# A change to a kernel

A Trainium2 kernel in raw Bass. Each change is traced through the code before it is run; then its result is given, and at the end why.

## The inputs

From the reference program:

~~~python
D_MODEL = 1024
BATCH = 1
SEQ = 256
DEPTH = 2
GRID_W = 64
CTX_LEN = 256
N_MIXERS = 4
Q_BLOCK = 128
ROPE_BASE = 10000.0
EPS = 1e-6
ADA_CHUNKS = 6
RET_HEADS = 4
RET_DK = D_MODEL // RET_HEADS
RET_DV = 2 * RET_DK
RET_CHUNK = 128
DIFF_HEADS = 8
DIFF_DH = D_MODEL // (2 * DIFF_HEADS)
DIFF_DV = 2 * DIFF_DH
NA_HEADS = 16
NA_DH = D_MODEL // NA_HEADS
NA_WIN_H = 8
NA_WIN_W = 16
MLA_HEADS = 16
MLA_Q_RANK = 256
MLA_KV_RANK = 128
MLA_NOPE = 64
MLA_ROPE = 32
MLA_V = 64
MLA_QK = MLA_NOPE + MLA_ROPE
FFN_HIDDEN = -(-8 * D_MODEL // (3 * 256)) * 256
N_MIXERS_2 = 2
D_FF = 4 * D_MODEL
CONV_WIDTH = 31
CONV_DIM = D_MODEL
MLSTM_INNER = 2 * D_MODEL
MLSTM_HEADS = 4
MLSTM_HEAD_DIM = MLSTM_INNER // MLSTM_HEADS
QKV_CONV_WIDTH = 5
CHUNK = 128
N_A = (DEPTH + 1) // 2
N_B = DEPTH // 2
ALPHA = (2 * DEPTH) ** 0.25
BETA = (8 * DEPTH) ** -0.25
LN_EPS = 1e-5
_drawn_inputs = setup_inputs
def setup_inputs(seed=0):
    out = dict(first_inputs(seed))
    for name, value in second_inputs(seed + 1).items():
        if name != "x":
            out[name + "_2"] = value
    return out
def setup_inputs(seed=0):
    import zlib
    import numpy as np
    out = dict(_drawn_inputs(seed))
    spreads = {}
    factors = {'ret_norm_g': 8.0,
     'diff_q_norm_g': 8.0,
     'diff_k_norm_g': 8.0,
     'diff_lambda': 8.0,
     'diff_subln_g': 24.052,
     'ada_b_2': 2.995,
     'conv_b_pw1_2': 8.0,
     'conv_b_dw_2': 8.0,
     'conv_ln_g_2': 35.719,
     'conv_ln_b_2': 41.824,
     'conv_b_pw2_2': 22.635,
     'ml_b_conv_2': 8.0,
     'ml_b_o_2': 26.115,
     'ml_gn_g_2': 28.546,
     'ml_skip_2': 28.586}
    for name, (base, spread) in spreads.items():
        noise = np.random.default_rng([zlib.crc32(name.encode()), seed]).standard_normal(out[name].shape)
        drawn = base * np.exp(spread * noise) if base else spread * noise
        out[name] = __import__('jax').numpy.asarray(drawn.astype(out[name].dtype))
    for name, factor in factors.items():
        out[name] = (out[name] * factor).astype(out[name].dtype)
    return out
~~~

## The kernel

This version passes the check below. Parts that the changes do not touch are left out, as marked.

~~~python
import math
from contextlib import ExitStack
import numpy as np
import concourse.bass as bass
from concourse import mybir
P = 128
D = 1024
LAT = 256
CTX = 256
TOK = LAT + CTX
DC = D // P
GRID_W = 64
RET_HEADS, RET_DK, RET_DV = 4, 256, 512
DIFF_HEADS, DIFF_DH, DIFF_DV = 8, 64, 128
FFN = 2816
FFN_C = FFN // P
MLP_HALF_C = 16
# ... lines 18 to 26 left out
ML_INNER, ML_HEADS, ML_DH, ML_TAPS = 2048, 4, 512, 5
MLC = ML_INNER // P
# ... lines 29 to 32 left out
ALPHA = 4 ** 0.25
EPS, LN_EPS = 1e-6, 1e-5
ADA_TILES = 48
PHASES = [("ret_qk", 16), ("ret_v", 16), ("ret_g", 16), ("ret_out", 16), ("ffn0_in", 44), ("ffn0_out", 22),
# ... lines 37 to 41 left out
FIRST = {}
_n = 0
for _name, _count in PHASES:
    FIRST[_name] = _n
    _n += _count
N_TILES = _n
COUNT = dict(PHASES)
MLP_PARTS = ((("mlp0a_in", "mlp0a_out", 0), ("mlp0b_in", "mlp0b_out", MLP_HALF_C)),
# ... lines 50 to 56 stand in the diff
for _t in range(MLC):
    UP += ([("g", 26 + _t)] if _t < 6 else []) + [("z", _t)]
# ... lines 59 to 65 left out
SLOTS = 4
LOOKAHEAD = SLOTS - 1
# ... lines 68 to 79 left out
SHARED = {"conv_w_hi_done": ("decay_exp", RET_HEADS),
# ... lines 81 to 97 left out
          "c4_raw": ("d_exp", 32),
          "c4_hi": ("d_score", 32),
          "lat_sum": ("ada_first4", 32),
# ... lines 101 to 115 stand in the diff
          "cin_lo_done": ("att_done", 3 * RET_HEADS),
# ... lines 117 to 136 left out
def program(nc, weights, ada, c_rows_d, x_t, ctx2_t, vecs_d, consts_d, ret_rope_d, ret_decay_d, diff_tab_d, lam_d,
# ... lines 138 to 143 left out
    MUL, ADD, SUB, MAX, MIN = ALU.mult, ALU.add, ALU.subtract, ALU.max, ALU.min
    ctx = ExitStack()
    with ctx:
        base = (nc.sbuf_base + 31) // 32 * 32
        def at(name, shape, offset, dt=F32):
            return nc.alloc_sbuf_tensor_at(name, shape, dt, offset=base + offset)
        K = 1024
        RAW = at("w_raw", [P, SLOTS, 1024], 0)
        WHI = at("w_hi", [P, SLOTS, 1024], 16 * K, F32R)
        WLO = at("w_lo", [P, SLOTS, 1024], 32 * K, F32R)
        X = at("x_res", [P, DC, TOK], 48 * K)
        H_AT, ARENA, TMP_AT, CONST_AT = 64 * K, 96 * K, 192 * K, 202 * K
        HHI = at("h_hi", [P, DC, TOK], H_AT, F32R)
        HLO = at("h_lo", [P, DC, TOK], H_AT + 16 * K, F32R)
        TMP = at("tmp", [P, 2560], TMP_AT)
        IDENT = at("ident", [P, P], CONST_AT)
        ONES = at("ones", [P, P], CONST_AT + 512)
        MOD = at("mod", [P, 4 * 2 * ADA_TILES], CONST_AT + 1024)
        VECS = at("vecs", [P, N_VEC], CONST_AT + 1024 + 1536)
        FUSE_AT = CONST_AT + 1024 + 1536 + 4 * ((N_VEC + 7) // 8 * 8)
        FUSE = at("fuse", [P, 6 * DC], FUSE_AT)
        CELL = at("cell", [P, 2], FUSE_AT + 6 * DC * 4)
# ... lines 166 to 185 left out
        RSTAT = at("ret_stat", [P, 32], H_AT + 30 * K)
# ... lines 187 to 210 left out
        DCOL = at("diff_col", [P, 256], ARENA + 88 * K)
# ... lines 212 to 222 left out
        def conv_rows(T, p, first, n=GRID_W):
            return T[:, p % CONV_RING, :].rearrange("p (r w) -> p r w", w=CONV_PITCH)[:, :, first:first + n]
        MHI = at("mlp_hi", [P, MLP_HALF_C, TOK], ARENA, F32R)
# ... lines 226 to 237 stand in the diff
        MV = at("ml_v", [P, 4, 2048], H_AT)
        BO = at("ml_b_o", [P, 4096], ARENA + 64 * K)
        MOG = at("ml_o_grp", [P, 2, 2, 1024], ARENA + 80 * K)
        XCL = at("ml_xc_lat", [P, MLC, LAT], ARENA + 64 * K)
# ... lines 242 to 245 left out
        MH = at("ml_h", [P, 2, 2048], ARENA + 32 * K)
# ... lines 247 to 257 left out
        MYHI = at("ml_y_hi", [P, MLC, LAT], ARENA, F32R)
        MYLO = at("ml_y_lo", [P, MLC, LAT], ARENA + 16 * K, F32R)
# ... lines 260 to 275 left out
        PS = [ctx.enter_context(nc.psum_tensor(f"bank{i}", [P, 512], F32)) for i in range(8)]
        sems = {}
        def S(name):
            held = SHARED[name][0] if name in SHARED else name
            if held not in sems:
                sems[held] = ctx.enter_context(nc.semaphore(held))
            return sems[held]
        def N(name, n):
            return (SHARED[name][1] if name in SHARED else 0) + n
        raw_full = [S(f"raw_full{s}") for s in range(SLOTS)]
        ada_full = [S(f"ada_full{s}") for s in range(2)]
        def vec(name, c=0, n=1):
            return VECS[:, VEC[name] + c:VEC[name] + c + n]
        def mod(layer, chunk, c, stream):
            a = layer * 2 * ADA_TILES + (chunk * DC + c) * 2 + stream
            return MOD[:, a:a + 1]
        STREAMS = ((0, slice(0, LAT)), (1, slice(LAT, TOK)))
# ... lines 293 to 312 left out
        def bank_ready(eng, ph, o, group=0):
# ... lines 314 to 317 left out
                eng.wait_ge(S("tile_done"), FIRST[ph] + COUNT[ph] // groups * (group + 1))
# ... lines 319 to 325 left out
        DO_TURNS = ((4, (0,)), (5, (1,)), (6, (2, 3)), (7, (4, 5)), (4, (6, 7)))
        block = ctx.enter_context(nc.Block())
# ... lines 328 to 396 left out
            sp.wait_ge(S("tile_done"), FIRST["ffn0_out"])
# ... lines 398 to 421 left out
        def _(pool):
# ... lines 423 to 438 left out
            pool.wait_ge(S("tile_done"), FIRST["ret_g"] + COUNT["ret_g"])
            pool.dma_start(RET_MASK[:, :, :], ret_decay_d[:, 2:4, :]).then_inc(S("mask_in"), 16)
            pool.wait_ge(S("tile_done"), FIRST["ffn0_out"] + COUNT["ffn0_out"])
# ... lines 442 to 452 left out
            pool.wait_ge(S("tile_done"), FIRST["ffn1_out"] + COUNT["ffn1_out"])
# ... lines 454 to 480 left out
            pool.wait_ge(S("tile_done"), FIRST["ml_q"] + COUNT["ml_q"])
# ... lines 482 to 494 left out
            pool.dma_start(XCL[:, :, :], xc_spill).then_inc(S("xcl_back"), 16)
            pool.wait_ge(S("ml_scores_done"), ML_HEADS)
            pool.dma_start(MZ2[:, :, :], z_spill).then_inc(S("z_back"), 16)
            for c in range(MLC):
                pool.wait_ge(S("ml_y_hi"), c + 1)
                pool.tensor_tensor(MYLO[:, c, :], tmp(c % 4, LAT), MYHI[:, c, :].bitcast(F32), SUB)\
# ... lines 501 to 506 stand in the diff
            mm = nc.tensor.matmul
            def split_mm(out, lhs, rhs, start, stop):
                mm(out, lhs[0], rhs[0], start=start, stop=False)
                mm(out, lhs[0], rhs[1], start=False, stop=False)
                return mm(out, lhs[1], rhs[0], start=False, stop=stop)
            def w(slot, a, n):
                return WHI[:, slot, a:a + n], WLO[:, slot, a:a + n]
            def half_rows(g0, banks, m, j, between):
                for s in range(LOOKAHEAD):
                    pe.wait_ge(S("w_lo_done"), g0 + s + 1)
# ... lines 517 to 528 left out
                            last.then_inc(S("tile_done"), 1)
            def half_cols(ph, hi, lo, ready, ready_base, bank_left, j, tail, steps):
                g0, n = FIRST[ph], COUNT[ph]
                for k in range(n - tail):
                    slot = (g0 + k) % SLOTS
# ... lines 534 to 542 left out
                    last.then_inc(S("tile_done"), 1)
# ... lines 544 to 560 left out
                        last.then_inc(S("tile_done"), tail)
# ... lines 562 to 581 left out
            def ln_steps(i, j, xbase):
# ... lines 583 to 589 left out
                if i == DC - 1:
                    for n in range(DC - 3, DC):
                        lat_square_sum(n, 1, j)
                    for c in range(DC):
                        pe.wait_ge(S("x_upd"), xbase + c + 1)
                        last = mm(PS[3][:, L_COLS], ONES[:, :], X[:, c, C_COLS], start=c == 0, stop=c == DC - 1)
                    last.then_inc(S("ln_sum_done"), 1)
            def ln_between(k, q):
# ... lines 598 to 604 stand in the diff
                def tile(t, i, s):
                    slot, bank = (g0 + s) % SLOTS, s % 8
                    pe.wait_ge(S("w_lo_done"), t + (g0 + 1))
# ... lines 608 to 615 stand in the diff
                    last.then_inc(S("tile_done"), 1)
                for s in range(LOOKAHEAD):
                    if half is None:
                        pe.wait_ge(S("w_lo_done"), g0 + s + 1)
                    pe.wait_ge(S(free[s % kinds]), granted + s // kinds + 1)
                if upd0 is not None:
                    pe.wait_ge(S("x_upd"), upd0 + LOOKAHEAD)
# ... lines 623 to 630 left out
                            last.then_inc(S("tile_done"), 1)
# ... lines 632 to 640 left out
            def gemm_cols(ph, T, hi, lo, ready, ready_base, bank_left=None):
# ... lines 642 to 653 left out
                    last.then_inc(S("tile_done"), 1)
# ... lines 655 to 668 left out
                    last.then_inc(S("tile_done"), 1)
            def square_sums(q, T, bank):
                for c in range(DC):
                    pe.wait_ge(S("sq_done"), q * DC + c + 1)
                    mm(PS[bank][:, 0:T], ONES[:, :], tmp(3 + c % 2, T), start=c == 0, stop=c == DC - 1)\
                        .then_inc(S("sq_used"), 1)
            def feature_sums(z, T, ready, ready_base, bank):
                for c in range(DC):
                    pe.wait_ge(S(ready), ready_base + c + 1)
                    last = mm(PS[bank][:, 0:T], ONES[:, :], z[:, c, 0:T], start=c == 0, stop=c == DC - 1)
                last.then_inc(S("ln_sum_done"), 1)
# ... lines 680 to 774 left out
                    last.then_inc(S("tile_done"), 1)
# ... lines 776 to 862 left out
                    last.then_inc(S("tile_done"), 1)
# ... lines 864 to 895 left out
                last.then_inc(S("tile_done"), 1)
# ... lines 897 to 921 left out
                        last.then_inc(S("tile_done"), 1)
# ... lines 923 to 933 left out
                conv_feature_sum(c)
# ... lines 935 to 953 stand in the diff
                        pe.wait_ge(S("w_lo_done"), g0 + n_half * half + s + 1)
                        if half == 0:
                            pe.wait_ge(S("mlp_free"), free0 + 2 * s + 2)
# ... lines 957 to 996 stand in the diff
                        out_tokens(done + COUNT[ph_in] - 8, before + 8)
                    elif n:
                        half_cols(ph_out, mhi, mlo, "mlp_free", before + 8, relu_left, 3, 2,
                                  lambda i: ln_steps(i, 3, xbase + 16))
                    else:
                        gemm_cols(ph_out, T, mhi, mlo, "mlp_free", before + 8, relu_left)
# ... lines 1003 to 1016 left out
            for n in range(LOOKAHEAD, COUNT["up"]):
                kind, t = UP[n]
                slot = (g0 + n) % SLOTS
                pe.wait_ge(S("w_lo_done"), g0 + n + 1)
                if kind == "g":
                    jc, ih = t // 2, t % 2
                    for half in range(2):
                        bank = PS[4 + 2 * ih + half]
# ... lines 1025 to 1037 left out
                last.then_inc(S("tile_done"), 1)
# ... lines 1039 to 1094 left out
                    last.then_inc(S("tile_done"), 1)
# ... lines 1096 to 1118 left out
                    last.then_inc(S("tile_done"), 1)
# ... lines 1120 to 1157 left out
            for h in range(ML_HEADS):
# ... lines 1159 to 1168 left out
                for n, (d, t, keys) in enumerate(parts):
# ... lines 1170 to 1172 left out
                    for i, j in enumerate(keys):
                        last = mm(PS[6 + n % 2][:, :], MPT(h, d)[:, j, t * P:(t + 1) * P],
                                  MV2[:, j, 512 * h:512 * (h + 1)], start=i == 0, stop=i == len(keys) - 1)
# ... lines 1176 to 1191 stand in the diff
            def f(out, in_, func, **kw):
                return nc.scalar.activation(out, in_, func, **kw)
            own = Chain(act, S("act_own"))
            def hi(n, slot, first=False):
                act.wait_ge(raw_full[slot], raw_full_value(n, slot))
                if not first:
                    act.wait_ge(S("tile_done"), n - LOOKAHEAD)
                f(WHI[:, slot, :], RAW[:, slot, :], ACT.Copy).then_inc(S("w_hi_done"), 1)
            def hi_ahead(ph, t, s):
                n0 = FIRST[ph] + LOOKAHEAD
                hi(t + n0, (n0 + s) % SLOTS, first=isinstance(t, int) and t + n0 < SLOTS)
            def weights_only(ph, less=0):
                tiles(act, COUNT[ph] - less, SLOTS, lambda t, i, s: hi_ahead(ph, t, s))
# ... lines 1205 to 1209 left out
            def squares(q, T, z, ready, ready_base, bank=0):
                for c in range(DC):
                    act.wait_ge(S(ready), ready_base + c + 1)
                    if c >= 2:
                        act.wait_ge(S("sq_used"), q * DC + c - 1)
                    f(tmp(3 + c % 2, T), z[:, c, 0:T], ACT.Square).then_inc(S("sq_done"), 1)
                f(CELL[:, 1:2], ONES[:, 0:1], ACT.Sqrt)
                std(q, T, bank, 1 if bank else 0)
            def h_hi(m, T, shift):
                for c in range(DC):
                    act.wait_ge(S("raw_done"), m * DC + c + 1)
                    for st, cols in STREAMS[:T // LAT]:
                        last = f(HHI[:, c, cols], hbuf(c)[:, cols], ACT.Identity, bias=shift(c, st))
                    last.then_inc(S("h_hi_done"), 1)
# ... lines 1224 to 1283 left out
            def fused_shift(c, st):
                return FUSE[:, 2 * DC + 2 * c + st:2 * DC + 2 * c + st + 1]
# ... lines 1286 to 1323 left out
                act.wait_ge(S("tile_done"), t + (FIRST["ret_g"] + 1))
# ... lines 1325 to 1371 left out
                        act.wait_ge(S("tile_done"), t + (FIRST[ph] + 1))
# ... lines 1373 to 1393 left out
                act.wait_ge(S("tile_done"), FIRST["diff_qk"] + t + 1)
# ... lines 1395 to 1465 left out
                    act.wait_ge(S("tile_done"), FIRST["pw1"] + t + 1)
# ... lines 1467 to 1478 left out
            for c in range(DC):
# ... lines 1480 to 1483 left out
                f(HHI[:, c, :], tmp(c % 2), ACT.Copy).then_inc(S("cz_hi_done"), 1)
            weights_only("pw2", 1)
# ... lines 1486 to 1497 stand in the diff
                    def tile(t, i, s):
                        hi_ahead(ph, t, s)
                        act.wait_ge(S("tile_done"), t + (FIRST[ph] + 1))
                        act.wait_ge(S("mlp_free"), t + (before + 7))
                        f(tmp(3 + s % 2, T), PS[s][:, 0:T], ACT.Relu).then_inc(S("m_relu_done"), 1)
                        act.wait_ge(S("m_relu_done"), t + (done + 1))
# ... lines 1504 to 1528 left out
                    act.wait_ge(S("tile_done"), FIRST["up"] + n + 1)
                    f(XMHI[:, t, :], PS[t % 4][:, :], ACT.Copy).then_inc(S("up_hi_done"), 1)
                elif kind == "z":
                    act.wait_ge(S("tile_done"), FIRST["up"] + n + 1)
# ... lines 1533 to 1565 left out
            act.wait_ge(S("tile_done"), FIRST["ml_k"])
# ... lines 1567 to 1604 left out
            last.then_inc(S("exp_m_done"), 1)
# ... lines 1606 to 1621 stand in the diff
            V = nc.vector
            own = Chain(dve, S("dve_own"))
            def lo(n, slot):
                dve.wait_ge(S("w_hi_done"), n + 1)
                V.tensor_tensor(WLO[:, slot, :], RAW[:, slot, :], WHI[:, slot, :].bitcast(F32), SUB)\
                    .then_inc(S("w_lo_done"), 1)
# ... lines 1628 to 1650 left out
            def weights_only(ph, n_ada=0, g0=0, area=None, less=0):
                def both(t, i, s):
                    lo_ahead(ph, t, s)
                    ada_tile(t, i, s, SLOTS, g0, area)
                tiles(dve, n_ada, SLOTS, both)
                tiles(dve, COUNT[ph] - less - n_ada, SLOTS, lambda t, i, s: lo_ahead(ph, t + n_ada, s + n_ada))
# ... lines 1657 to 1690 left out
            def residual(ph, T, layer, gate, x0):
                for o in range(DC):
                    bank_ready(dve, ph, o)
                    for st, cols in streams(T):
                        last = V.scalar_tensor_tensor(X[:, o, cols], PS[o][:, cols], mod(layer, gate, o, st),
                                                      X[:, o, cols], MUL, ADD)
                    last.then_inc(S("x_upd"), 1)
                dve.wait_ge(S("x_upd"), x0 + DC)
# ... lines 1699 to 1703 left out
                        dve.wait_ge(S("tile_done"), FIRST[ph] + COUNT[ph] - tail)
# ... lines 1705 to 1719 left out
                    dve.wait_ge(S("tile_done"), FIRST[ph] + COUNT[ph])
# ... lines 1721 to 1797 left out
                    V.tensor_tensor(X[:, c, C_COLS], X[:, c, C_COLS], tmp(2)[:, C_COLS], SUB).then_inc(S("z_centered"), 1)
# ... lines 1799 to 1810 left out
                    V.tensor_tensor(z[:, c, 0:T], z[:, c, 0:T], tmp(2, T), SUB).then_inc(S("z_centered"), 1)
# ... lines 1812 to 1814 left out
                V.scalar_tensor_tensor(a, x, -1.0, x, MUL, MAX).then_inc(S("ls_abs"), 1)
# ... lines 1816 to 1860 left out
                dve.wait_ge(S("tile_done"), FIRST["ret_qk"] + t + 1)
# ... lines 1862 to 1960 left out
                        dve.wait_ge(S("tile_done"), t + (FIRST[ph] + t0 + 1))
# ... lines 1962 to 2151 left out
                dve.wait_ge(S("tile_done"), FIRST["pw1"] + t + 1)
# ... lines 2153 to 2183 left out
            def norm_gains(g, b, j, layer, first):
                a = layer * 2 * ADA_TILES
                sc, sh = (MOD[:, a + 2 * DC * k:a + 2 * DC * (k + 1)] for k in (first + 1, first))
                gain, bias = vec(g, 8 * j, DC), vec(b, 8 * j, DC)
                f_gain, f_bias = FUSE[:, 0:2 * DC], FUSE[:, 2 * DC:4 * DC]
                a_gain, a_bias = FUSE[:, 4 * DC:5 * DC], FUSE[:, 5 * DC:6 * DC]
                for st in range(2):
                    V.tensor_tensor(f_gain[:, st::2], sc[:, st::2], gain, MUL)
                    V.tensor_tensor(f_bias[:, st::2], sc[:, st::2], bias, MUL)
                V.tensor_scalar(a_gain, gain, ALPHA, None, MUL)
                own(V.tensor_scalar(a_bias, bias, ALPHA, None, MUL))
                own(V.tensor_tensor(f_bias, f_bias, sh, ADD))
            for c in range(DC):
                for st, cols in STREAMS:
                    g = mod(2, 2, c, st)
                    own(V.tensor_tensor(FUSE[:, 0:1], vec("b_pw2", c), g, MUL))
                    last = V.tensor_scalar(X[:, c, cols], X[:, c, cols], ALPHA, FUSE[:, 0:1], MUL, ADD)
# ... lines 2201 to 2229 stand in the diff
                        tok_centered(t, half)
# ... lines 2231 to 2236 stand in the diff
                    return f_gain[:, 2 * c + st:2 * c + st + 1]
                def bias_of(c, st):
                    return f_bias[:, 2 * c + st:2 * c + st + 1]
                if half is not None:
                    ph, n, gate = half
                    ln_halves(ph, q, m, n, ln, 2, gate, gain_of, bias_of)
                    return
                layer_norm(ln, q, T, X)
                modulate(m, T, gain_of, bias_of)
            def keep_x(c, T):
                own(V.tensor_tensor(X[:, c, 0:T], X[:, c, 0:T], tmp(2, T), MUL))
                a_gain, a_bias = FUSE[:, 4 * DC:5 * DC], FUSE[:, 5 * DC:6 * DC]
                own(V.tensor_scalar(X[:, c, 0:T], X[:, c, 0:T], a_gain[:, c:c + 1], a_bias[:, c:c + 1], MUL, ADD))
            def weights_and_keep(ph, T, n_ada=0, g0=0, area=None):
                for t in range(COUNT[ph]):
# ... lines 2252 to 2254 left out
                    if 4 <= t < 4 + DC:
                        keep_x(t - 4, T)
# ... lines 2257 to 2264 stand in the diff
                        lo_ahead(ph, t, s)
# ... lines 2266 to 2268 left out
                        dve.wait_ge(S("m_relu_done"), t + (done + 1))
# ... lines 2270 to 2278 left out
                    elif j == 0:
# ... lines 2280 to 2285 left out
                        norm_gains("ln2_g", "ln2_b", 0, 3, 0)
# ... lines 2287 to 2307 stand in the diff
                    norm_modulate(ln + 1, q + 1, 6, T, (ph_out, 3, 5))
# ... lines 2309 to 2327 left out
            dve.wait_ge(S("tile_done"), FIRST["up"] + COUNT["up"])
# ... lines 2329 to 2512 left out
            for h in range(ML_HEADS):
                z, r = MH[:, 1, 512 * h:512 * (h + 1)], ML_HEADS + h
# ... lines 2515 to 2536 stand in the diff
    pos = np.arange(LAT)
# ... lines 2538 to 2540 left out
def _constants():
# ... lines 2542 to 2558 left out
    block = (p[:, None] // DIFF_DH == p[None, :] // DIFF_DH).astype(f32)
# ... lines 2560 to 2574 left out
    return np.stack([a, b], axis=1).reshape(-1, P, 1024)
def _cols(w):
    k, n = w.shape
    return w.reshape(k // P, P, n // 1024, 1024).transpose(2, 0, 1, 3).reshape(-1, P, 1024)
def _col_halves(w):
    return w.reshape(-1, 2, P, 2, 512).transpose(3, 0, 2, 1, 4).reshape(-1, P, 1024)
# ... lines 2581 to 2583 left out
    return np.stack([kinds[kind][t] for kind, t in UP])
def _chunks(v):
    return v.reshape(-1, P).T
def kernel(**inputs):
# ... lines 2588 to 2594 left out
    def mlp(j):
        w1 = _rows(a["mlp_w1_2"][j])
        if j:
            return [w1, _col_halves(a["mlp_w2_2"][j])]
        w2 = _cols(a["mlp_w2_2"][j])
        return [w1[:16], w2[:16], w1[16:], w2[16:]]
    ret, diff, pw1 = a["ret_w_in"][0], a["diff_w_in"][0], a["conv_w_pw1_2"][0]
    up = a["ml_w_up_2"][0]
    diff_rows = _rows(diff[:, :2048])
    parts = [_rows(ret[:, :2048]), _cols(ret[:, 2048:4096]), _rows(ret[:, 4096:]), _cols(a["ret_w_out"][0]),
# ... lines 2605 to 2611 stand in the diff
                                                                 a["ada_w_2"][0], a["ada_w_2"][1])])
# ... lines 2613 to 2653 left out
    assert vecs.shape == (P, N_VEC)
# ... lines 2655 to 2661 stand in the diff
              "w_gate": w_gate, "sel": sel, "ln_rows": ln_rows}
# ... lines 2663 to 2671 left out
~~~

## The check

Each version is built for the chip and then run in the instruction-level simulator with its race detector on. The run must end, and the outputs must be finite and agree with the reference within bounds. A version can fail by a data race, a semaphore race, a deadlock, NaN or inf, wrong values, a read of memory that it has not written, or a refusal by the build. The simulator fills memory that was never written with NaN and refuses most reads of bytes that still belong to an earlier tile.

## Change 1, to the kernel above

~~~diff
--- before.py
+++ after.py
@@ -50,7 +50,7 @@
              (("mlp1_in", "mlp1_out", 2 * MLP_HALF_C),))
 BANK_PHASES = [("ret_v", 2, 8), ("ret_out", 1, 8), ("ffn0_out", 1, 8), ("diff_v", 1, 8), ("diff_out", 1, 8),
                ("ffn1_out", 1, 8), ("pw2", 1, 8), ("mlp0a_out", 1, 8), ("mlp0b_out", 1, 8), ("ml_v", 2, 8),
-               ("ml_o", 4, 4), ("ml_k", 2, 8), ("ml_q", 2, 8), ("down", 1, 8)]
+               ("ml_o", 4, 4), ("ml_k", 2, 8), ("ml_q", 2, 8)]
 UP = [("x", 0), ("x", 1), ("x", 2)]
 for _t in range(3, MLC):
     UP += [("g", 2 * (_t - 3)), ("g", 2 * (_t - 3) + 1), ("x", _t)]
@@ -101,15 +101,24 @@
           "lat_centered": ("ada_first5", 32),
           "x_part": ("ada_first6", 32),
           "ctx_bank": ("ada_first7", 32),
-          "g2_diag": ("d_max", 32),
-          "g2_rows": ("d_p", 16),
-          "g2_copied": ("d_pt", 16),
+          "g_diag": ("d_max", 32),
+          "f1_raw": ("d_max", 33),
+          "g_rows": ("d_p", 16),
+          "g_copied": ("d_pt", 16),
           "x_turned": ("d_tr", 16),
-          "y_tok": ("d_pv", 16),
-          "tok_var": ("do_hi_done", 5),
-          "tok_std": ("ls_abs", 2),
+          "zn_turned": ("d_tr", 17),
+          "down_tok": ("d_pv", 16),
+          "y_tok": ("d_pv", 17),
+          "down_var": ("do_hi_done", 5),
+          "tok_var": ("do_hi_done", 7),
+          "down_std": ("ls_abs", 2),
+          "tok_std": ("ls_abs", 4),
           "tok_out": ("ls_u", 2),
-          "x_kept": ("ls_ln", 2),
+          "down_nmr": ("ls_ln", 2),
+          "zn_act": ("ls_exp", 2),
+          "zn_dve": ("d_exp", 40),
+          "f0_hi": ("d_p", 20),
+          "f1_hi": ("d_score", 40),
           "ln_rows_in": ("tri_in", 16),
           "conv_w_lo_done": ("decay_used", RET_HEADS),
           "cin_hi_done": ("on_done", 4 * RET_HEADS),
@@ -226,12 +235,20 @@
         MLO = at("mlp_lo", [P, MLP_HALF_C, TOK], ARENA + 32 * K, F32R)
         MHI1 = at("mlp1_hi", [P, 2 * MLP_HALF_C, LAT], ARENA, F32R)
         MLO1 = at("mlp1_lo", [P, 2 * MLP_HALF_C, LAT], ARENA + 32 * K, F32R)
-        LNROWS = at("ln_rows", [P, 2, 1024], ARENA + 64 * K)
-        G2ROW = at("g2_row", [P, 2, 512], ARENA + 72 * K)
-        ZTOK = at("z_tok", [P, 2, 2, 512], ARENA + 76 * K)
-        G2DIAG = at("g2_diag", [P, DC, P], ARENA + 84 * K)
-        ZSTAT = at("z_stat", [P, 2, 12], ARENA + 88 * K)
-        ZCOL = at("z_col", [P, 2, 4], ARENA + 89 * K)
+        ZD = at("z_down", [P, 2, 2, 512], ARENA + 64 * K)
+        LNROWS = at("ln_rows", [P, 4, 1024], ARENA + 72 * K)
+        ZTOK = at("z_tok", [P, 2, 2, 512], ARENA + 88 * K)
+        GDIAG = at("g_diag", [P, 2 * DC, P], H_AT + 16 * K)
+        SPARE = at("h_spare", [P, DC, TOK], H_AT)
+        ZCOLS = at("z_cols", [P, 64], H_AT + 31 * K)
+        ZSTAT = ZCOLS[:, 0:24].rearrange("p (t n) -> p t n", t=2)
+        ZCOL = ZCOLS[:, 32:40].rearrange("p (t n) -> p t n", t=2)
+        def gate_row(g, half):
+            a = (4, 0)[g] + 2 * half
+            return SPARE[:, a:a + 2, LAT:TOK]
+        def halves(T):
+            return T.rearrange("p (a n) -> p a n", a=2)
+        FRAW = [TMP[:, 1024 * t:1024 * (t + 1)].rearrange("p (c n) -> p c n", c=DC) for t in range(2)]
         XMHI = at("xm_hi", [P, MLC, TOK], ARENA, F32R)
         XMLO = at("xm_lo", [P, MLC, TOK], ARENA + 32 * K, F32R)
         MZ = at("ml_z", [P, MLC, LAT], ARENA + 64 * K)
@@ -501,6 +518,12 @@
                     .then_inc(S("ml_y_lo"), 1)
             pool.wait_ge(S("ml_y_raw"), MLC)
             pool.dma_start(LNROWS[:, :, :], ln_rows_d).then_inc(S("ln_rows_in"), 16)
+            for t in range(1, LOOKAHEAD):
+                n = FIRST["mlp1_in"] + t
+                pool.wait_ge(S("w_lo_done"), n)
+                pool.wait_ge(S("w_hi_done"), n + 1)
+                pool.tensor_tensor(WLO[:, n % SLOTS, :], RAW[:, n % SLOTS, :], WHI[:, n % SLOTS, :].bitcast(F32), SUB)\
+                    .then_inc(S("w_lo_done"), 1)
             relu_lo(1, LAT)
         @block.tensor
         def _(pe):
@@ -598,7 +621,7 @@
                 if 1 <= k < 5:
                     for i in (2 * k - 2, 2 * k - 1):
                         ctx_square_sum(q, i)
-            def gemm_rows(ph, T, m, free, body=8, granted=0, upd0=None, half=None, bank_left=None):
+            def gemm_rows(ph, T, m, free, body=8, granted=0, upd0=None, half=None):
                 g0, kinds = FIRST[ph], len(free)
                 for name in free:
                     pe.sem_inc(S(name), 8 // kinds)
@@ -608,8 +631,6 @@
                     pe.wait_ge(S(free[s % kinds]), i * (body // kinds) + (granted + s // kinds + 1))
                     if upd0 is not None and isinstance(t, int) and t < 8:
                         pe.wait_ge(S("x_upd"), upd0 + t + 1)
-                    if bank_left is not None and isinstance(t, int) and t < 8:
-                        bank_left(t)
                     for k in range(DC):
                         last = split_mm(PS[bank][:, 0:T], w(slot, k * P, P), (HHI[:, k, 0:T], HLO[:, k, 0:T]),
                                         k == 0, k == DC - 1)
@@ -935,19 +956,19 @@
             square_sums(4, TOK, 7)
             pe.wait_ge(S("std_done"), 5)
             half_cols("pw2", HHI, HLO, "cz_lo_done", 0, None, 2, 2, lambda i: ln_steps(i, 2, 32))
-            def g2_rows_left(t):
-                if t >= 6:
-                    pe.wait_ge(S("g2_copied"), N("g2_copied", t - 5))
+            def tok_block(ph, hi, lo, half, s, t, stop):
+                n_half = COUNT[ph] // 2
+                slot = (FIRST[ph] + n_half * half + s) % SLOTS
+                tok = slice(t * P, (t + 1) * P)
+                for kk in range(2):
+                    k = 2 * s + kk
+                    last = split_mm(PS[2 * t + half][:, :], (hi[:, k, tok], lo[:, k, tok]),
+                                    w(slot, 512 * kk, 512), k == 0, stop and kk == 1)
+                return last
             def out_tokens(relu0, free0):
                 g0, n_half = FIRST["mlp1_out"], MLP_HALF_C
-                def block(half, s, t, start, stop):
-                    slot = (g0 + n_half * half + s) % SLOTS
-                    tok = slice(t * P, (t + 1) * P)
-                    for kk in range(2):
-                        k = 2 * s + kk
-                        last = split_mm(PS[2 * t + half][:, :], (MHI1[:, k, tok], MLO1[:, k, tok]),
-                                        w(slot, 512 * kk, 512), start and kk == 0, stop and kk == 1)
-                    return last
+                def block(half, s, t):
+                    return tok_block("mlp1_out", MHI1, MLO1, half, s, t, s == n_half - 1)
                 for half in range(2):
                     tail = 0 if half == 0 else LOOKAHEAD
                     for s in range(n_half - tail):
@@ -957,40 +978,32 @@
                         for t in range(2):
                             if s == 0:
                                 pe.wait_ge(S("m_relu_done"), relu0 + 2 * t + half + 1)
-                            last = block(half, s, t, s == 0, s == n_half - 1)
-                            if s == n_half - 1 and t == 0:
-                                last.then_inc(S("y_tok"), 1)
+                            last = block(half, s, t)
                         last.then_inc(S("tile_done"), 1)
-                    if half == 0:
-                        pe.wait_ge(S("x_kept"), N("x_kept", 1))
-                        pe.wait_ge(S("m_relu_done"), relu0 + 8)
-                        for t in range(2):
-                            for c in range(DC):
-                                last = nc.tensor.transpose(PS[4 + 2 * t + c // 4][:, c % 4 * P:(c % 4 + 1) * P],
-                                                           X[:, c, t * P:(t + 1) * P], IDENT[:, :])
-                        last.then_inc(S("x_turned"), 1)
                 for s in range(n_half - LOOKAHEAD, n_half):
                     pe.wait_ge(S("w_lo_done"), g0 + n_half + s + 1)
-                    last = block(1, s, 0, False, s == n_half - 1)
+                    last = block(1, s, 0)
                 last.then_inc(S("y_tok"), 1)
                 for s in range(n_half - LOOKAHEAD, n_half):
-                    last = block(1, s, 1, False, s == n_half - 1)
+                    last = block(1, s, 1)
                 last.then_inc(S("y_tok"), 1)
+            def turn_normed():
+                for t in range(2):
+                    pe.wait_ge(S("zn_dve"), N("zn_dve", t + 1))
+                    pe.wait_ge(S("zn_act"), N("zn_act", t + 1))
+                    for c in range(DC):
+                        last = nc.tensor.transpose(PS[4 + 2 * t + c // 4][:, c % 4 * P:(c % 4 + 1) * P],
+                                                   ZD[:, t, c // 4, c % 4 * P:(c % 4 + 1) * P], IDENT[:, :])
+                        if c % 4 == 3:
+                            last.then_inc(S("zn_turned"), 1)
             def mlp(j, T, q, m, xbase):
                 if j:
-                    feature_sums(X, T, "x_upd", xbase, 0)
-                    square_sums(q, T, 1)
-                    pe.wait_ge(S("g2_diag"), N("g2_diag", 1))
-                    for half in range(2):
-                        mm(PS[6 + half][:, :], ONES[:, :], G2DIAG[:, 4 * half:4 * half + 4, :]
-                           .rearrange("p c n -> p (c n)"), start=True, stop=True).then_inc(S("g2_rows"), 1)
-                    pe.wait_ge(S("std_done"), q + 1)
+                    turn_normed()
                 mhi, mlo = (MHI, MLO) if j == 0 else (MHI1, MLO1)
                 for n, (ph_in, ph_out, done) in enumerate(MLP_PARTS[j]):
                     before = done + 8 * (2 * j + n)
                     gemm_rows(ph_in, T, m, ["mlp_free"], granted=before, upd0=xbase + 8 if n else None,
-                              half=None if j or n else (2, lambda k: ln_between(k, q)),
-                              bank_left=g2_rows_left if j else None)
+                              half=None if j or n else (2, lambda k: ln_between(k, q)))
                     def relu_left(o, n=done + COUNT[ph_in] - 8):
                         pe.wait_ge(S("m_relu_done"), n + o + 1)
                     if j:
@@ -1176,16 +1189,51 @@
                     last.then_inc(S("ml_num"), 1)
                 if h + 2 < ML_HEADS:
                     ml_scores(h + 2)
-            pe.wait_ge(S("hn_done"), 8)
-            for f in range(MLC):
+            pe.wait_ge(S("g_diag"), N("g_diag", 1))
+            for n, bank in enumerate((0, 2, 1, 3)):
+                mm(PS[bank][:, :], ONES[:, :], GDIAG[:, 4 * n:4 * n + 4, :].rearrange("p c n -> p (c n)"),
+                   start=True, stop=True).then_inc(S("g_rows"), 1)
+            def turn_h(f):
                 if f >= 4:
                     pe.wait_ge(S("ml_y_done"), f - 3)
                 for t in range(2):
-                    last = nc.tensor.transpose(PS[f % 4][:, t * P:(t + 1) * P], MH[:, t, f * P:(f + 1) * P],
+                    last = nc.tensor.transpose(PS[4 + f % 4][:, t * P:(t + 1) * P], MH[:, t, f * P:(f + 1) * P],
                                                IDENT[:, :])
                 last.then_inc(S("hn_tr"), 1)
-            pe.wait_ge(S("ml_y_done"), 16)
-            gemm_cols("down", LAT, MYHI, MYLO, "ml_y_lo", 0)
+            g0, n_half = FIRST["down"], MLC // 2
+            def down_block(half, s, t):
+                return tok_block("down", MYHI, MYLO, half, s, t, s == n_half - 1)
+            pe.wait_ge(S("hn_done"), 8)
+            for f in range(4):
+                turn_h(f)
+            for s in range(n_half):
+                for f in range(4 + 2 * s, min(6 + 2 * s, MLC)):
+                    turn_h(f)
+                pe.wait_ge(S("w_lo_done"), g0 + s + 1)
+                pe.wait_ge(S("ml_y_lo"), 2 * s + 2)
+                for t in range(2):
+                    if s == 0:
+                        pe.wait_ge(S("g_copied"), N("g_copied", t + 1))
+                    last = down_block(0, s, t)
+                last.then_inc(S("tile_done"), 1)
+            pe.wait_ge(S("ml_y_done"), MLC)
+            for t in range(2):
+                for c in range(DC):
+                    last = nc.tensor.transpose(PS[4 + 2 * t + c // 4][:, c % 4 * P:(c % 4 + 1) * P],
+                                               X[:, c, t * P:(t + 1) * P], IDENT[:, :])
+            last.then_inc(S("x_turned"), 1)
+            pe.wait_ge(S("g_copied"), N("g_copied", 4))
+            for s in range(n_half - LOOKAHEAD):
+                pe.wait_ge(S("w_lo_done"), g0 + n_half + s + 1)
+                for t in range(2):
+                    last = down_block(1, s, t)
+                last.then_inc(S("tile_done"), 1)
+            for s in range(n_half - LOOKAHEAD, n_half):
+                pe.wait_ge(S("w_lo_done"), g0 + n_half + s + 1)
+                last = down_block(1, s, 0)
+            last.then_inc(S("down_tok"), 1)
+            for s in range(n_half - LOOKAHEAD, n_half):
+                down_block(1, s, 1).then_inc(S("tile_done"), 1)
             mlp(1, LAT, 7, 7, 32 + 8 + 16)
         @block.scalar
         def _(act):
@@ -1486,12 +1534,6 @@
             def mlp(j, T, q, m, ln):
                 if j == 0:
                     ln_halves("pw2", q, m, 2, ln, fused_shift)
-                else:
-                    squares(q, T, X, "z_centered", ln * DC, 1)
-                    h_hi(m, T, fused_shift)
-                    for half in range(2):
-                        act.wait_ge(S("g2_rows"), N("g2_rows", half + 1))
-                        f(G2ROW[:, half, :], PS[6 + half][:, :], ACT.Copy).then_inc(S("g2_copied"), 1)
                 mhi = MHI if j == 0 else MHI1
                 for n, (ph, ph_out, done) in enumerate(MLP_PARTS[j]):
                     before = done + 8 * (2 * j + n)
@@ -1606,16 +1648,65 @@
             for h in range(1, ML_HEADS):
                 for d in range(2):
                     ml_exps(h, d)
+            act.wait_ge(S("ml_scores_done"), ML_HEADS)
+            for g in range(2):
+                for c in range(DC):
+                    last = f(GDIAG[:, DC * g + c, :], IDENT[:, :], ACT.Copy, scale=mod(3, (2, 5)[g], c, 0))
+            last.then_inc(S("g_diag"), 1)
+            f(CELL[:, 1:2], ONES[:, 0:1], ACT.Sqrt)
             act.wait_ge(S("ret_var"), 17)
             f(GN_VAR, GN_VAR, ACT.Sqrt).then_inc(S("ret_std"), 1)
             act.wait_ge(S("ret_nmr"), 17)
             for h in range(ML_HEADS):
                 z = MH[:, 0, 512 * h:512 * (h + 1)]
                 f(z, z, ACT.Identity, scale=GN_RSTD[:, h:h + 1], bias=GN_NMR[:, h:h + 1]).then_inc(S("hn_done"), 1)
-            for c in range(MLC):
+            def copy_gate_row(n):
+                act.wait_ge(S("g_rows"), N("g_rows", n + 1))
+                f(gate_row(n // 2, n % 2), halves(PS[(0, 2, 1, 3)[n]][:, :]), ACT.Copy).then_inc(S("g_copied"), 1)
+            def y_hi(c):
                 act.wait_ge(S("ml_y_raw"), c + 1)
                 f(MYHI[:, c, :], tmp(c % 4, LAT), ACT.Copy).then_inc(S("ml_y_hi"), 1)
-            weights_only("down")
+            for n in range(2):
+                copy_gate_row(n)
+            for c in range(6):
+                y_hi(c)
+            for n in range(2, 4):
+                copy_gate_row(n)
+            for t in range(COUNT["down"] - 2):
+                hi_ahead("down", t, t)
+                if t < 5:
+                    y_hi(6 + 2 * t)
+                    y_hi(7 + 2 * t)
+            def down_root(t):
+                act.wait_ge(S("down_var"), N("down_var", t + 1))
+                f(ZCOL[:, t, 2:3], ZCOL[:, t, 1:2], ACT.Sqrt, bias=vec("eps", 1)).then_inc(S("down_std"), 1)
+            def down_normed(t):
+                act.wait_ge(S("down_nmr"), N("down_nmr", t + 1))
+                f(ZD[:, t, 1, :], ZD[:, t, 1, :], ACT.Identity, scale=ZCOL[:, t, 3:4], bias=ZCOL[:, t, 0:1])\
+                    .then_inc(S("zn_act"), 1)
+            def fused_gain(c):
+                return FUSE[:, 2 * c:2 * c + 1]
+            def turned(t, c):
+                return PS[4 + 2 * t + c // 4][:, c % 4 * P:(c % 4 + 1) * P]
+            def first_features(g):
+                act.wait_ge(S("zn_turned"), N("zn_turned", g // 2 + 1))
+                for c in (2 * g, 2 * g + 1):
+                    f(FRAW[0][:, c, :], turned(0, c), ACT.Identity, scale=fused_gain(c), bias=fused_shift(c, 0))
+                    last = f(HHI[:, c, 0:P], turned(0, c), ACT.Identity, scale=fused_gain(c), bias=fused_shift(c, 0))
+                last.then_inc(S("f0_hi"), 1)
+            hi_ahead("down", 14, 14)
+            down_root(0)
+            down_normed(0)
+            hi_ahead("down", 15, 15)
+            for g in range(2):
+                first_features(g)
+            down_root(1)
+            first_features(2)
+            down_normed(1)
+            first_features(3)
+            for g in range(4):
+                act.wait_ge(S("f1_raw"), N("f1_raw", g + 1))
+                f(HHI[:, 2 * g:2 * g + 2, P:LAT], FRAW[1][:, 2 * g:2 * g + 2, :], ACT.Copy).then_inc(S("f1_hi"), 1)
             mlp(1, LAT, 7, 7, 3)
         @block.vector
         def _(dve):
@@ -2201,29 +2292,31 @@
                     own(last)
             norm_gains("ln1_g", "ln1_b", 0, 2, 3)
             weights_only("pw2", less=2)
-            def tok_sum(t, half):
-                z = ZTOK[:, t, half, :]
-                own(V.tensor_tensor(z, PS[2 * t + half][:, :], G2ROW[:, half, :], MUL))
-                own(V.tensor_tensor(z, z, PS[4 + 2 * t + half][:, :], ADD))
-            def tok_stats(t, half):
-                own(V.bn_stats(ZSTAT[:, t, 6 * half:6 * half + 6], ZTOK[:, t, half, :]))
+            def tok_sum(z, g, t, half, rest):
+                z = z[:, t, half, :]
+                own(V.tensor_tensor(halves(z), halves(PS[2 * t + half][:, :]), gate_row(g, half), MUL))
+                own(V.tensor_tensor(z, z, rest, ADD))
+            def tok_stats(z, t, half):
+                own(V.bn_stats(ZSTAT[:, t, 6 * half:6 * half + 6], z[:, t, half, :]))
+            def turned(t, half):
+                return PS[4 + 2 * t + half][:, :]
             def tok_var(t):
                 V.bn_aggr(ZCOL[:, t, 0:2], ZSTAT[:, t, :]).then_inc(S("tok_var"), 1)
             def tok_centered(t, half):
                 z = ZTOK[:, t, half, :]
-                V.scalar_tensor_tensor(z, z, ZCOL[:, t, 0:1], LNROWS[:, 0, 512 * half:512 * half + 512], SUB, MUL)
+                V.scalar_tensor_tensor(z, z, ZCOL[:, t, 0:1], LNROWS[:, 2, 512 * half:512 * half + 512], SUB, MUL)
             def tok_out(t, half):
                 z = ZTOK[:, t, half, :]
-                V.scalar_tensor_tensor(z, z, ZCOL[:, t, 3:4], LNROWS[:, 1, 512 * half:512 * half + 512], MUL, ADD)\
+                V.scalar_tensor_tensor(z, z, ZCOL[:, t, 3:4], LNROWS[:, 3, 512 * half:512 * half + 512], MUL, ADD)\
                     .then_inc(S("tok_out"), 1)
             def tok_rstd(t):
                 dve.wait_ge(S("tok_std"), N("tok_std", t + 1))
                 own(V.reciprocal(ZCOL[:, t, 3:4], ZCOL[:, t, 2:3]))
             def tok_norm():
                 for t in range(2):
-                    dve.wait_ge(S("y_tok"), N("y_tok", t + 2))
-                    tok_sum(t, 1)
-                    tok_stats(t, 1)
+                    dve.wait_ge(S("y_tok"), N("y_tok", t + 1))
+                    tok_sum(ZTOK, 1, t, 1, ZD[:, t, 1, :])
+                    tok_stats(ZTOK, t, 1)
                     tok_var(t)
                     dve.wait_ge(S("tok_var"), N("tok_var", t + 1))
                     for half in range(2):
@@ -2231,6 +2324,39 @@
                     tok_rstd(t)
                     for half in range(2):
                         tok_out(t, half)
+            def mlp_residual(t, half):
+                z, cols = ZD[:, t, half, :], slice(512 * half, 512 * half + 512)
+                own(V.scalar_tensor_tensor(z, z, ALPHA, LNROWS[:, 0, cols], MUL, MUL))
+                own(V.scalar_tensor_tensor(z, LNROWS[:, 1, cols], ALPHA, z, MUL, ADD))
+            def down_norm(t):
+                tok_sum(ZD, 0, t, 1, turned(t, 1))
+                tok_stats(ZD, t, 1)
+                V.bn_aggr(ZCOL[:, t, 0:2], ZSTAT[:, t, :]).then_inc(S("down_var"), 1)
+                dve.wait_ge(S("down_var"), N("down_var", t + 1))
+                dve.wait_ge(S("down_std"), N("down_std", t + 1))
+                own(V.reciprocal(ZCOL[:, t, 3:4], ZCOL[:, t, 2:3]))
+                own(V.scalar_tensor_tensor(ZCOL[:, t, 0:1], ZCOL[:, t, 0:1], -1.0, ZCOL[:, t, 3:4], MUL, MUL))
+                dve.sem_inc(S("down_nmr"), 1)
+                V.tensor_scalar(ZD[:, t, 0, :], ZD[:, t, 0, :], ZCOL[:, t, 3:4], ZCOL[:, t, 0:1], MUL, ADD)\
+                    .then_inc(S("zn_dve"), 1)
+            def down_features():
+                for g in range(2):
+                    part = slice(4 * g, 4 * g + 4)
+                    dve.wait_ge(S("f0_hi"), N("f0_hi", 2 * g + 2))
+                    V.tensor_tensor(HLO[:, part, 0:P], FRAW[0][:, part, :], HHI[:, part, 0:P].bitcast(F32), SUB)
+                for g in range(5):
+                    if g < 4:
+                        dve.wait_ge(S("zn_turned"), N("zn_turned", 2 + g // 2 + 1))
+                        for c in (2 * g, 2 * g + 1):
+                            last = V.tensor_scalar(FRAW[1][:, c, :], turned(1, c // 4)[:, c % 4 * P:(c % 4 + 1) * P],
+                                                   FUSE[:, 2 * c:2 * c + 1], FUSE[:, 2 * DC + 2 * c:2 * DC + 2 * c + 1],
+                                                   MUL, ADD)
+                        last.then_inc(S("f1_raw"), 1)
+                    if g:
+                        part = slice(2 * g - 2, 2 * g)
+                        dve.wait_ge(S("f1_hi"), N("f1_hi", g))
+                        V.tensor_tensor(HLO[:, part, P:LAT], FRAW[1][:, part, :], HHI[:, part, P:LAT].bitcast(F32), SUB)\
+                            .then_inc(S("h_lo_done"), 2)
             def norm_modulate(ln, q, m, T, half=None):
                 f_gain, f_bias = FUSE[:, 0:2 * DC], FUSE[:, 2 * DC:4 * DC]
                 def gain_of(c, st):
@@ -2257,8 +2383,10 @@
             def mlp(j, T, q, m, ln, x0):
                 layer = 2 + j
                 if j:
-                    norm_gains("ln1_g", "ln1_b", j, layer, 3)
-                norm_modulate(ln, q, m, T, None if j else ("pw2", 2, 2))
+                    down_features()
+                    dve.wait_ge(S("w_lo_done"), FIRST["mlp1_in"] + LOOKAHEAD)
+                else:
+                    norm_modulate(ln, q, m, T, ("pw2", 2, 2))
                 for n, (ph, ph_out, done) in enumerate(MLP_PARTS[j]):
                     before = done + 8 * (2 * j + n)
                     def tile(t, i, s):
@@ -2287,21 +2415,17 @@
                         for t in range(8, COUNT[ph_out] - 2):
                             lo_ahead(ph_out, t, t)
                     else:
+                        dve.wait_ge(S("ln_rows_in"), N("ln_rows_in", 16))
                         for t in range(COUNT[ph_out] - LOOKAHEAD):
                             lo_ahead(ph_out, t, t)
-                            if 4 <= t < 4 + DC:
-                                keep_x(t - 4, T)
-                            if t == 4 + DC:
-                                dve.sem_inc(S("x_kept"), 1)
+                            if 4 <= t < 8:
+                                mlp_residual((t - 4) // 2, t % 2)
+                            if t == 18:
+                                dve.wait_ge(S("tile_done"), FIRST[ph_out] + MLP_HALF_C)
                             if t in (18, 21):
-                                if t == 18:
-                                    dve.wait_ge(S("tile_done"), FIRST[ph_out] + MLP_HALF_C)
-                                    dve.wait_ge(S("x_turned"), N("x_turned", 1))
-                                    dve.wait_ge(S("g2_copied"), N("g2_copied", 2))
-                                tok_sum(t // 3 - 6, 0)
+                                tok_sum(ZTOK, 1, t // 3 - 6, 0, ZD[:, t // 3 - 6, 0, :])
                             if t in (19, 22):
-                                tok_stats(t // 3 - 6, 0)
-                        dve.wait_ge(S("ln_rows_in"), N("ln_rows_in", 16))
+                                tok_stats(ZTOK, t // 3 - 6, 0)
                     if j == 0 and n == 0:
                         residual(ph_out, T, layer, 5, x0 + 8 * n)
                 if j == 0:
@@ -2515,22 +2639,36 @@
                 V.tensor_scalar(z, z, GN_RSTD[:, r:r + 1], GN_NMR[:, r:r + 1], MUL, ADD).then_inc(S("hn_done"), 1)
             dve.wait_ge(S("z_back"), 16)
             dve.wait_ge(S("xcl_back"), N("xcl_back", 16))
-            for c in range(MLC):
+            def y_chunk(c):
                 y = tmp(c % 4, LAT)
                 if c >= 4:
                     dve.wait_ge(S("ml_y_lo"), c - 3)
                 dve.wait_ge(S("hn_tr"), c + 1)
-                V.scalar_tensor_tensor(y, PS[c % 4][:, 0:LAT], vec("gn_g", c), XCL[:, c, :], MUL, ADD)\
+                V.scalar_tensor_tensor(y, PS[4 + c % 4][:, 0:LAT], vec("gn_g", c), XCL[:, c, :], MUL, ADD)\
                     .then_inc(S("ml_y_done"), 1)
                 dve.wait_ge(S("ml_y_done"), c + 1)
                 V.tensor_tensor(y, y, MZ2[:, c, :], MUL).then_inc(S("ml_y_raw"), 1)
-            for t in range(COUNT["down"]):
+            for c in range(6):
+                y_chunk(c)
+            for t in range(COUNT["down"] - 2):
                 lo_ahead("down", t, t)
-                if t == 4:
-                    for c in range(DC):
-                        last = V.tensor_scalar(G2DIAG[:, c, :], IDENT[:, :], mod(3, 5, c, 0), None, MUL)
-                    last.then_inc(S("g2_diag"), 1)
-            residual("down", LAT, 3, 2, 56)
+                if t < 5:
+                    y_chunk(6 + 2 * t)
+                    y_chunk(7 + 2 * t)
+                if t == 5:
+                    norm_gains("ln1_g", "ln1_b", 1, 3, 3)
+                if t == 9:
+                    dve.wait_ge(S("tile_done"), FIRST["down"] + MLC // 2)
+                    dve.wait_ge(S("x_turned"), N("x_turned", 1))
+                    dve.wait_ge(S("g_copied"), N("g_copied", 4))
+                if t in (9, 11):
+                    tok_sum(ZD, 0, t // 2 - 4, 0, turned(t // 2 - 4, 0))
+                if t in (10, 12):
+                    tok_stats(ZD, t // 2 - 5, 0)
+            dve.wait_ge(S("down_tok"), N("down_tok", 1))
+            down_norm(0)
+            dve.wait_ge(S("tile_done"), FIRST["down"] + COUNT["down"])
+            down_norm(1)
             mlp(1, LAT, 7, 7, 3, 64)
 def _rope_angles(quarter):
     inv = np.power(np.float32(10000.0), -np.arange(quarter, dtype=np.float32) / np.float32(quarter))
@@ -2605,7 +2743,7 @@
              *ffn(0), diff_rows[8:], diff_rows[:8], _cols(diff[:, 2048:]), _cols(a["diff_w_out"][0]), *ffn(1),
              _pairs(_rows(pw1[:, D:]), _rows(pw1[:, :D])), _cols(a["conv_w_pw2_2"][0]), *mlp(0),
              _up(up, a["ml_w_q_2"][0]), _cols(a["ml_w_v_2"][0]), _cols(a["ml_w_o_2"][0]),
-             _cols(a["ml_w_k_2"][0]), _cols(a["ml_w_q_2"][0]), _cols(a["ml_w_down_2"][0]), *mlp(1)]
+             _cols(a["ml_w_k_2"][0]), _cols(a["ml_w_q_2"][0]), _col_halves(a["ml_w_down_2"][0]), *mlp(1)]
     weights = np.concatenate(parts)
     assert weights.shape[0] == N_TILES
     ada = np.concatenate([w.T.reshape(ADA_TILES, P, D) for w in (a["ada_w"][0], a["ada_w"][1],
@@ -2655,7 +2793,8 @@
     consts, ret_rope, ret_decay, diff_tab, sel = _constants()
     lam = np.broadcast_to(a["diff_lambda"][0].reshape(1, 256), (P, 256))
     b_o = np.broadcast_to(a["ml_b_o_2"][0].reshape(1, 4096), (P, 4096))
-    ln_rows = np.broadcast_to(np.stack([a["ln2_g_2"][1], a["ln2_b_2"][1]])[None], (P, 2, D))
+    ln_rows = np.stack([a["ln1_g_2"][1], a["ln1_b_2"][1], a["ln2_g_2"][1], a["ln2_b_2"][1]])
+    ln_rows = np.broadcast_to(ln_rows[None], (P, 4, D))
     w_gate = a["ml_w_gate_2"][0].reshape(3, MLC, P, 16).transpose(2, 0, 1, 3).reshape(P, 3, 256)
     arrays = {"weights": weights, "ada": ada, "c_rows": c_rows, "x_t": x_t, "ctx2_t": ctx2_t, "vecs": vecs, "consts": consts,
               "ret_rope": ret_rope, "ret_decay": ret_decay, "diff_tab": diff_tab, "lam": lam, "b_o": b_o,
~~~

### Trace

**Step 1. Hunks in order.**
1. `down` leaves `BANK_PHASES`.
2. `SHARED`: new aliases `g_diag`, `f1_raw`, `g_rows`, `g_copied`, `zn_turned`, `down_tok`, `down_var`, `down_std`, `down_nmr`, `zn_act`, `zn_dve`, `f0_hi`, `f1_hi`; bases of `y_tok`, `tok_var`, `tok_std` move.
3. New `ZD`, `GDIAG`, `SPARE`, `ZCOLS`, `FRAW`; `LNROWS` grows to 4 rows; `ZTOK` moves.
4. Pool writes `WLO` for `mlp1_in` tiles 1, 2 and increments `w_lo_done`.
5. and 6. `gemm_rows` loses `bank_left`.
7. and 8. `tok_block`, `turn_normed` (banks 4 to 7); one `y_tok` increment goes.
9. PE: gate rows in banks 0, 2, 1, 3; `turn_h` in banks 4 to 7; `down` in token layout.
10. and 11. ACT: old norm removed; `GDIAG`, gate copies, `FRAW[0]`, `HHI`.
12. to 16. DVE: `down_norm`, `down_features`, `mlp_residual`; `residual("down", ...)` removed.
17. and 18. Host: `_col_halves`, four `ln_rows`.

**Step 2. Alias counts.** `d_max`: 32, `g_diag` once gives 33, the base of `f1_raw`. `d_p`: 16 plus four `g_rows` gives 20. `d_tr`: 16 plus one `x_turned` gives 17. `d_pv`: 16, `down_tok` 17, `y_tok` waits 18 and 19 against two increments. `do_hi_done` 5 to 7 and `ls_abs` 2 to 4 match two increments each. `zn_dve` on `d_exp` at 40 needs `c4_raw` to add 8 to 32, and the same for `f1_hi`; those lines are left out. The printed bases agree.

**Step 3. Addresses.** `ZD` is ARENA+64K to 72K, `LNROWS` 72K to 88K, `ZTOK` 88K to 96K, ending at `TMP_AT`. `XCL` covers 64K to 80K, so `LNROWS` overlaps it; the DMA waits `ml_y_raw` 16, which DVE reaches after its last `XCL` read. `ZD` is first written at DVE t=9, after PE's `x_turned`, which follows `ml_y_done` 16. `GDIAG` is 8 KiB at H_AT+16K, chunks 0 to 3 of `HLO`. `ZCOLS` at H_AT+31K is `HLO` chunk 7, columns 256 to 319, outside 0:LAT. Gate rows sit in columns 256:512 of `HHI`, which `mlp1_in` does not read. Some of the H area occupants of the mLSTM phase are left out.

**Step 4. Gate-row banks.** The matmuls into banks 0, 2, 1, 3 wait only `g_diag`; the former `hn_done` 8 wait now comes later. ACT sends `g_diag` after `ml_scores_done` 4 and its own `ml_exps`. Whether DVE still reads those banks in the mLSTM tail is decided in left-out lines. `down_block(0, 0, t)` writes banks 0 and 2 behind `g_copied` t+1, and copies n=0, 1 read banks 0, 2. Half 1 waits `g_copied` 4, covering banks 1 and 3.

**Step 5. Does the y interleave cycle?** PE s=0 runs `turn_h(4), turn_h(5)`, needing `ml_y_done` 1, 2. DVE chunks 4, 5 need `ml_y_lo` 1, 2 from Pool, which needs `y_hi`; ACT reaches it after two gate copies. PE s needs `w_lo_done` g0+s+1 and turns 4+2s, 5+2s first. DVE t runs `lo` of g0+3+t, needing ACT `hi`, needing `tile_done` g0+t, then chunks 6+2t, 7+2t, turned at PE s=t+1 before its waits. PE s=t+1 waits `ml_y_lo` 2t+4, produced one trip earlier. At s=5 the turns end with 14, 15. No cycle forms.

**Step 6. Tile counts.** `down` increments `tile_done` 8 + 5 + 3 = 16. ACT `hi_ahead("down", 14)` is tile g0+17, waits g0+14, met at the first token-1 tail block. Its slot held g0+13, whose token-0 block precedes in matmul order. Tile g0+18 waits g0+15. Both hold.

**Step 7. Pool on `w_lo_done`.** Let M = FIRST["mlp1_in"] = g0+16. DVE t=13 makes `lo(M)`, value M+1. Pool n=M+1 waits M+1, then n=M+2 waits M+2. DVE waits M+3 before its next `lo`. Increments are chained by waits. `WLO` reuse is covered through `w_hi_done`, which follows `tile_done`. Operands are all SBUF, and Pool already writes F32R `MYLO` with this op. ACT issues `hi(M+1)` after `tile_done` g0+14, independent of Pool, so the chain advances.

**Step 8. Norm chain.** `tok_sum` uses one PSUM input per instruction. `down_nmr` is a `sem_inc` behind `own(...)`; if `own` waits on completion, as the removed `x_kept` use implies, it is ordered; `Chain` is left out. `turn_normed` t overwrites banks 4+2t, 5+2t after `zn_dve` t+1, which follows the reads of `turned(t, ·)`. `down_norm(1)` follows `tile_done` g0+16.

**Step 9. `x_upd` count.** The removed `residual("down")` gave 8 increments, 56 to 64. The removed `feature_sums` consumed them. For j=1, `upd0` is None and `residual` is limited to j=0. `std_done`, `sq_done`, `z_centered` lose producer and consumer together. `h_lo_done` gets 4×2 = 8, as before; `h_hi_done` gets none, and whether the left-out prologue of `gemm_rows` waits on it is unseen.

**Step 10. `HLO[:, part, 0:P]` carries no increment.** PE waits `h_lo_done`, incremented by later DVE instructions. The Trainium skill, "PSUM — Partial Sum Buffer", gives the VectorE queue as strict FIFO with updates firing on completion; the `f1_raw` instructions and waits lie between. `HHI` columns 0:P are covered by DVE's `f0_hi` waits, P:LAT by `f1_hi`. A step of 2 skips odd values, but each odd wait is met by one increment only.

**Step 11. Banks in `mlp1_in`.** Tile s writes bank s. Banks 0, 2 were read before `zn_dve`; banks 1, 3 likewise, and PE waited for both. Banks 4, 5 are read by ACT `first_features`, banks 6, 7 by DVE g=0..3. The prologue needs all eight chunks of `h_lo_done`, the last after `f1_hi` 4, hence after every such read. Concurrent readers: ACT on 4, 5 and DVE on 6, 7 differ. ACT g=0, 1 read bank 4 while PE may write bank 5.

**Step 12. `FRAW` over `TMP`.** Columns 0:2048 held the y buffers; Pool's last read precedes `ml_y_lo` 16, waited by PE at s=7, upstream of `zn_turned`. Later Relu writes to `tmp(3..4)` follow `tile_done` M+1, after the `HLO` subtractions. `FUSE` gains from DVE t=5 reach ACT through `zn_turned`.

**Step 13. Values.** `keep_x` formerly left ALPHA·(gain·z+bias); `mlp_residual` forms this from rows 0, 1 after `ln_rows_in`, and after `zn_turned` waits show the transposes of `ZD` finished. Gate g=0 is chunk 2, g=1 chunk 5; n//2 and `4*n` agree. `_col_halves` on 2048 rows gives 16 tiles, half-major, matching `n_half` 8. `SPARE` is F32 over F32R bytes, and `mlp1_in` reads none of the gate-row columns written through it. `mlp1_out` releases `tile_done` as before; half 1 bank reuse follows `m_relu_done`.

**Step 14. Weighing.** No printed line gives a certain fault. The open risks, in order: early gate-row matmuls and `GDIAG` against left-out mLSTM tail accesses, the unsignalled `HLO` write, unseen alias counts. The riskiest printed new access is Pool's `WLO` write and its `w_lo_done` increment, closed by `dve.wait_ge(S("w_lo_done"), FIRST["mlp1_in"] + LOOKAHEAD)`. The forecast is a pass, with a race as the likeliest failure.

Verdict before the run: it passes the check (chance of passing: 57 in 100).

### Result

The version passed the check.

## Why change 1 passed

A near version failed with a data race:

~~~text
PsumBankConflict: PSUM bank conflict (core 0): Activation READ(bank4) and the earlier PE WRITE(bank4) both use PSUM bank 4, partitions 0-31, and nothing orders them: the earlier instruction is PE instruction #13462 and engine Activation is only synchronized with PE instructions through #13460.
Prior Instruction I-16335 :  PE Matmult out=[dt.float32@bank4_set+384:[[512, 128], [1, 128]]] in=[dt.float32@ident_56_set:[[128, 128], [1, 128]], dt.float32@z_down_124_set+384:[[2048, 128], [1, 128]]] start_tensor_calc=True stop_tensor_calc=True is_transpose=True tile_size=(128, 128) tile_position=(0, 0)  update:S[d_tr]++1
[cut]
~~~

From that version to this one (the hunks that bear on the fault; 2 others are left out):

~~~diff
--- before.py
+++ after.py
@@ -994,5 +995,5 @@
                         last = nc.tensor.transpose(PS[4 + 2 * t + c // 4][:, c % 4 * P:(c % 4 + 1) * P],
                                                    ZD[:, t, c // 4, c % 4 * P:(c % 4 + 1) * P], IDENT[:, :])
-                        if c % 2:
+                        if c % 4 == 3:
                             last.then_inc(S("zn_turned"), 1)
             def mlp(j, T, q, m, xbase):
@@ -1689,5 +1690,5 @@
                 return PS[4 + 2 * t + c // 4][:, c % 4 * P:(c % 4 + 1) * P]
             def first_features(g):
-                act.wait_ge(S("zn_turned"), N("zn_turned", g + 1))
+                act.wait_ge(S("zn_turned"), N("zn_turned", g // 2 + 1))
                 for c in (2 * g, 2 * g + 1):
                     f(FRAW[0][:, c, :], turned(0, c), ACT.Identity, scale=fused_gain(c), bias=fused_shift(c, 0))
@@ -1705,8 +1706,6 @@
             first_features(3)
             for g in range(4):
-                act.wait_ge(S("zn_turned"), N("zn_turned", 4 + g + 1))
-                for c in (2 * g, 2 * g + 1):
-                    last = f(HHI[:, c, P:LAT], turned(1, c), ACT.Identity, scale=fused_gain(c), bias=fused_shift(c, 0))
-                last.then_inc(S("f1_hi"), 1)
+                act.wait_ge(S("f1_raw"), N("f1_raw", g + 1))
+                f(HHI[:, 2 * g:2 * g + 2, P:LAT], FRAW[1][:, 2 * g:2 * g + 2, :], ACT.Copy).then_inc(S("f1_hi"), 1)
             mlp(1, LAT, 7, 7, 3)
         @block.vector
@@ -2348,9 +2347,10 @@
                 for g in range(5):
                     if g < 4:
-                        dve.wait_ge(S("zn_turned"), N("zn_turned", 4 + g + 1))
+                        dve.wait_ge(S("zn_turned"), N("zn_turned", 2 + g // 2 + 1))
                         for c in (2 * g, 2 * g + 1):
-                            own(V.tensor_scalar(FRAW[1][:, c, :], turned(1, c // 4)[:, c % 4 * P:(c % 4 + 1) * P],
-                                                FUSE[:, 2 * c:2 * c + 1], FUSE[:, 2 * DC + 2 * c:2 * DC + 2 * c + 1],
-                                                MUL, ADD))
+                            last = V.tensor_scalar(FRAW[1][:, c, :], turned(1, c // 4)[:, c % 4 * P:(c % 4 + 1) * P],
+                                                   FUSE[:, 2 * c:2 * c + 1], FUSE[:, 2 * DC + 2 * c:2 * DC + 2 * c + 1],
+                                                   MUL, ADD)
+                        last.then_inc(S("f1_raw"), 1)
                     if g:
                         part = slice(2 * g - 2, 2 * g)
~~~

The riskiest place is the hand-over of banks 4 to 7 in `turn_normed`. Four transposes fill one bank, `PS[4 + 2 * t + c // 4]`. The near version incremented `zn_turned` under `if c % 2:`, after c = 1, 3, 5, 7, and `first_features(0)` waited for the first increment only. ACT then read the columns of c = 0, 1 in bank 4 while PE could still write c = 2, 3 there. The message matches: the unordered PE write is the transpose at `bank4_set+384` (3 × 128, c = 3) with `S[d_tr]++1`, #13462, and ACT is synchronised only through #13460, two earlier, c = 1.

The rule comes from the Trainium skill, "PSUM — Partial Sum Buffer": two engines on one bank and quadrant collide even at disjoint columns, with an error and wrong data on the chip. The message agrees.

This version increments under `if c % 4 == 3:`, once per finished bank, four in all. ACT waits `g // 2 + 1` (1, 1, 2, 2 for banks 4, 4, 5, 5); DVE waits `2 + g // 2 + 1` (3, 3, 4, 4 for banks 6, 6, 7, 7). ACT also copies token 1 from `FRAW[1]` behind `f1_raw`, leaving DVE the only reader of banks 6 and 7; the earlier two-reader form was a likely second conflict, which the message does not name.

The trace in hindsight. The forecast was right. Step 11 decided it: ACT on banks 4, 5, DVE on 6, 7, ACT on bank 4 while PE writes bank 5. It never quoted `c % 4 == 3` or counted the `zn_turned` waits, and step 14 named Pool's `WLO` write as riskiest instead. Step 5 miscounts one distance: the `ml_y_lo` value 2t+4 that PE waits for at s=t+1 ends with chunk 2t+3, which DVE makes in trip t-2 (or before the loop), two trips earlier and not one; its conclusion that no cycle forms still holds. Steps 2, 3, 4, 8, 9 and 11 rested on left-out lines (alias totals, H area occupants, mLSTM bank readers, `Chain`, the `gemm_rows` prologue); the pass settles these for the simulator only. Step 10 argued from queue order; each `f1_hi` wait follows a later DVE completion, `f1_raw`, so the write is covered as long as DVE instructions complete in order, which the race detector accepted.

To carry over. Where several PE transposes fill one PSUM bank and another engine reads parts of it, check that the increment sits on the last write into the bank, or on a later PE transpose, matmul or drain, and that each wait value maps to a finished bank, unless PE waits for the reader before it writes the rest. Check also that ACT and DVE do not read the same bank unordered.
